# Transformer layers with latent, sparse and dilated attention, memory and feed-forward

A Trainium2 kernel in raw Bass, and a series of changes to it. Each change is traced through the code, then its result is given.

SyncE streams weight pieces into the two halves of `raw`, and GpSimd splits each into a high part `WH` and a low part `WL`. TensorE multiplies them with split activations such as `HH` and `HL` into the PSUM tensors `PA` to `PC`, and ScalarE and VectorE evacuate, normalise and form the next activations in SBUF. A device loop runs `DEPTH` = 2 layers, and a Python loop then adds a "dsa" and a "dil" layer. All order between engines comes from named semaphores, and `Counts` computes almost every wait's threshold from tallies kept per engine. The program is built twice: the first build records in `trips` how much each loop trip adds to every tally, and the second uses those numbers to form thresholds from the loop register.

## The inputs

The reference program's inputs, by name, type and shape:

~~~text
x: float32 [1, 512, 1024]
p: float32 [2, 1, 512, 256]
positions: int32 [1, 512]
g_ffn1_pre: float32 [2, 1024]
w1_gate: float32 [2, 1024, 2816]
w1_up: float32 [2, 1024, 2816]
w1_down: float32 [2, 2816, 1024]
g_ffn1_post: float32 [2, 1024]
g_mix_pre: float32 [2, 1024]
w_in: float32 [2, 1024, 2208]
g_mla_q: float32 [2, 384]
w_mla_uq: float32 [2, 384, 768]
g_mla_kv: float32 [2, 256]
w_mla_ukv: float32 [2, 256, 1024]
w_conv: float32 [2, 3, 256]
w_out: float32 [2, 1024, 1024]
g_mix_post: float32 [2, 1024]
g_ffn2_pre: float32 [2, 1024]
w2_gate: float32 [2, 1024, 2816]
w2_up: float32 [2, 1024, 2816]
w2_down: float32 [2, 2816, 1024]
g_ffn2_post: float32 [2, 1024]
g_ple_pre: float32 [2, 1024]
w_ple_gate: float32 [2, 1024, 1024]
w_ple_proj: float32 [2, 256, 1024]
g_ple_post: float32 [2, 1024]
mem_2: float32 [1, 256, 1024]
positions_2: int32 [1, 512]
l0_norm_mix_2: float32 [1024]
l0_norm_mem_2: float32 [1024]
l0_w_in_2: float32 [1024, 2120]
l0_w_mem_kv_2: float32 [1024, 512]
l0_w_out_2: float32 [1024, 1024]
l0_norm_ffn_2: float32 [1024]
l0_w_gate_up_2: float32 [1024, 5632]
l0_w_down_2: float32 [2816, 1024]
l1_norm_mix_2: float32 [1024]
l1_norm_mem_2: float32 [1024]
l1_w_in_2: float32 [1024, 2560]
l1_w_mem_kv_2: float32 [1024, 512]
l1_w_out_2: float32 [512, 1024]
l1_norm_ffn_2: float32 [1024]
l1_w_gate_up_2: float32 [1024, 5632]
l1_w_down_2: float32 [2816, 1024]
final_norm_2: float32 [1024]
~~~

## The kernel

This version passes the check below. Parts that the changes do not touch are left out, as marked.

~~~python
from contextlib import ExitStack, contextmanager
import numpy as np
import concourse.bass as bass
from concourse import mybir
P = 128
D, S, DEPTH = 1024, 512, 2
KD = D // P
QB = S // P
PLE = 256
HD = 64
FF = 2816
KF = FF // P
QR, KVR = 384, 256
KQ, KKV = QR // P, KVR // P
MH, NOPE, ROPE = 8, 64, 32
MQ = NOPE + ROPE
SBH = 4
MEM = 256
MB = MEM // P
TOPK = min(256, S // 4)
IDXH = 8
EPS = 1e-6
BASE = 10000.0
NEG = -1e30
TAKEN = -3e38
TILES = 8
DOWN = (8, 8, KF - 16)
UP_PIECES, DOWN_PIECES = 2 * KF, 3 * KD
FFN_PIECES = UP_PIECES + DOWN_PIECES
IN_A, IN_DSA, IN_DIL = 18, 18, 20
LAYER_PIECES = 2 * FFN_PIECES + IN_A + MH + KD + 2 + KD
PIECES = DEPTH * LAYER_PIECES + (IN_DSA + 4 + KD + FFN_PIECES) + (IN_DIL + 4 + KD // 2 + FFN_PIECES)
V_POST1, V_POST2, V_PRE_MIX, V_POST_MIX, V_PRE2, V_PRE_PLE, V_POST_PLE, V_NEXT = range(0, 64, 8)
V_MQ, V_MKV, V_CONV = 64, 67, 69
NV = V_CONV + 6
W_FFN0, W_MIX1, W_FFN1, W_FINAL, W_MEM0, W_MEM1, W_FIRST = range(0, 56, 8)
W_INV = 56
NW = W_INV + 3
C_ID, C_TRI, C_ONEN, C_PMLA, C_PFULL, C_PIDX = range(0, 6 * P, P)
NC_F = 6 * P
M_CAUSAL, M_STRICT, M_DIL16, M_BAND = 0, P, 2 * P, 3 * P
NM = 3 * P + QB * S
F32, F32R, BF16, I32 = mybir.dt.float32, mybir.dt.float32r, mybir.dt.bfloat16, mybir.dt.int32
ALU, ACT, AX = mybir.AluOpType, mybir.ActivationFunctionType, mybir.AxisListType
TWO_PI = 2.0 * np.pi
PI_A = float(np.float32(6.28125))
PI_B = float(int((TWO_PI - PI_A) * 2 ** 20) / 2 ** 20)
PI_C = float(TWO_PI - PI_A - PI_B)
ROUND = 12582912.0
class Counts:
    def __init__(self, engine, credit, trips):
        self.e, self.credit, self.trips = engine, credit, trips
        self.items, self.loops, self.calls = {}, [], 0
    def _value(self, s):
        v = self.items.get(s.name, 0)
        for i, per in self.loops:
            if per.get(s.name, 0):
                v = i * per[s.name] + v
        return v
    def full(self, s, k=1):
        self.items[s.name] = self.items.get(s.name, 0) + k
        return self._value(s) + self.credit.get(s.name, 0)
    def room(self, s, k=1):
        self.items[s.name] = self.items.get(s.name, 0) + k
        return self._value(s)
    def now(self, s):
        return self._value(s) + self.credit.get(s.name, 0)
    @contextmanager
    def loop(self, n):
        self.calls += 1
        key = (str(self.e.engine), self.calls)
        self.e.nop(nofuse=True)
        with self.e.Fori(0, n) as i:
            before = dict(self.items)
            self.loops.append((i, self.trips.get(key, {})))
            yield i
            self.loops.pop()
        per = {s: v - before.get(s, 0) for s, v in self.items.items()}
        self.trips[key] = per
        for s, v in per.items():
            self.items[s] = before.get(s, 0) + n * v
def program(nc, A, trips):
    ctx = ExitStack()
    at = [-(-nc.sbuf_base // 32) * 32]
    def region(n):
        o = at[0]
        at[0] += n
        assert at[0] <= nc.sbuf_usable_end, at[0]
        return o
    def sb(name, shape, dt=F32, offset=None):
        n = int(np.prod(shape[1:])) * (2 if dt == BF16 else 4)
        o = region(-(-n // 32) * 32) if offset is None else offset
        return nc.alloc_sbuf_tensor_at(name, list(shape), dt, offset=o)
    KB = 1024
    X = sb("X", [P, KD, S])
    HH = sb("HH", [P, KD, S], F32R)
    HL = sb("HL", [P, KD, S], F32R)
    raw = sb("raw", [P, 2, TILES * P])
    WH = sb("WH", [P, 2, TILES * P], F32R)
    WL = sb("WL", [P, 2, TILES * P], F32R)
    RS = sb("RS", [P, S])
    RY = sb("RY", [P, S])
    YSS = sb("YSS", [P, S])
    SQ = sb("SQ", [P, 2, S])
    T = sb("T", [P, 2, S])
    TLo = region(2 * KB)
    TL = sb("TL", [P, S], offset=TLo)
    Yo = region(16 * KB)
    Y = sb("Y", [P, KD, S], offset=Yo)
    GS, US = Y[:, 0:2], Y[:, 2:4]
# ... lines 111 to 113 left out
    VALL = sb("VALL", [P, DEPTH * NV + NW])
    VL = sb("VL", [P, NV])
# ... lines 116 to 121 left out
    WIT = sb("WIT", [P, QB, IDXH])
    ar = region(88 * KB)
    HIDH = sb("HIDH", [P, KF, S], F32R, offset=ar)
    HIDL = sb("HIDL", [P, KF, S], F32R, offset=ar + KF * 2 * KB)
    PROJ = sb("PROJ", [P, 20, S], offset=ar)
    QM = sb("QM", [P, MH, S], offset=ar + 40 * KB)
# ... lines 128 to 130 left out
    SEL = [sb(f"SEL{b}", [P, (b + 1) * P], BF16, offset=ar + 53 * KB + b * (b + 1) * 128) for b in range(QB)]
    CH = sb("CH", [P, KQ + KKV, S], F32R, offset=ar + 56 * KB)
    CL = sb("CL", [P, KQ + KKV, S], F32R, offset=ar + 66 * KB)
    NH = sb("NH", [P, KD, MEM], F32R, offset=ar + 56 * KB)
    NL = sb("NL", [P, KD, MEM], F32R, offset=ar + 64 * KB)
    KVM = sb("KVM", [P, 4, MEM], offset=ar + 72 * KB)
    VT = sb("VT", [P, 3, QB, 4 * HD], offset=ar + 76 * KB)
    VTM = VT[:, 0:2].rearrange("p a b c -> p (a b c)").rearrange("p (b c) -> p b c", b=QB)
    VMEM = sb("VMEM", [P, MB, 4 * HD], offset=TLo)
    PH = sb("PH", [P, 2, S], F32R, offset=ar + 40 * KB)
    PL = sb("PL", [P, 2, S], F32R, offset=ar + 44 * KB)
    PRAW = sb("PRAW", [P, 2, S], offset=ar + 48 * KB)
    NRAW = sb("NRAW", [P, KD, MEM], offset=Yo)
    PR = sb("PR", [P, 2, 2 * S], offset=Yo)
    PRT = sb("PRT", [P, 2, 2 * S], offset=Yo + 8 * KB)
    SBE = sb("SBE", [P, 2, S], offset=Yo)
    SBL = sb("SBL", [P, 10 * P], offset=Yo + 4 * KB)
    SBW = sb("SBW", [P, 10 * P], offset=Yo + 9 * KB)
    MRAW = sb("MRAW", [P, NM], offset=ar)
    POSI = sb("POSI", [P, 2, S], I32, offset=ar + 20 * KB)
    PA, PB, PC, PD = (ctx.enter_context(nc.psum_tensor(f"ps{x}", [P, 2, S], F32)) for x in "ABCD")
    MS_Y, MS_X = PD[:, 0], PD[:, 1]
    credit = {}
    def sem(name, start=0):
        credit[name] = start
        return ctx.enter_context(nc.semaphore(name))
    landed = [sem("w_landed0"), sem("w_landed1")]
    w_hi = sem("w_hi")
    w_split = sem("w_split", 2)
    piece_used = sem("piece_used", 2)
    consts_in = sem("consts_in")
    consts_ok = sem("consts_ok")
# ... lines 163 to 195 left out
    W_AT = DEPTH * NV
    w_col = lambda c: VALL[:, W_AT + c:W_AT + c + 1]
    v_col = lambda c: VL[:, c:c + 1]
    def mla_rows():
        for h in range(MH):
            for b in range(QB):
                n = (b + 1) * P
                q = QM[0:MQ, h, b * P:(b + 1) * P]
                yield h, q, [(PROJ[0:MQ, h, 0:n], mb[:, M_CAUSAL:M_CAUSAL + P], b * P, 0, n)], \
                    [VTM[:, j, h * HD:(h + 1) * HD] for j in range(b + 1)], slice(b * P, (b + 1) * P)
# ... lines 206 to 227 left out
    def mem_rows(first_q):
        for h in range(4):
            r = slice(64 * (h % 2), 64 * (h % 2) + 64)
            for b in range(QB):
                yield h, PROJ[r, first_q + h // 2, b * P:(b + 1) * P], \
                    [(KVM[r, h // 2, :], None, 0, 0, MEM)], \
                    [VMEM[:, j, h * HD:(h + 1) * HD] for j in range(MB)], slice(b * P, (b + 1) * P)
    RAN = {"mla": lambda: list(mla_rows()), "dsa": lambda: list(dsa_rows()), "dil": lambda: list(dil_rows()),
           "mem_dsa": lambda: list(mem_rows(16)), "mem_dil": lambda: list(mem_rows(18))}
    O_AT = {"mla": 2, "dsa": 0, "dil": 0, "mem_dsa": 6, "mem_dil": 2}
    def score_bank(n):
        return (PA, PB)[n % 2]
    def row_width(row):
        return max(seg[-2] + seg[-1] for seg in row[2])
    def groups(values):
        return [(g, min(4, len(values) - g)) for g in range(0, len(values), 4)]
    def rope_list(which):
        if which == "mla":
            return [(PROJ[:, 17], P, tabM, C_PMLA)] + [(QM[:, h], MQ, tabM, C_PMLA) for h in range(MH)]
        if which == "dsa":
            return [(PROJ[:, c], P, tabI, C_PIDX) for c in range(10, 15)] + \
                [(PROJ[:, c], P, tabF, C_PFULL) for c in range(8)]
        return [(PROJ[:, 6 * g + c], P, tabF, C_PFULL) for g in range(3) for c in range(4)]
# ... lines 251 to 263 left out
    SB_UNITS = [(h, b) for h in range(SBH) for b in reversed(range(QB))]
# ... lines 265 to 269 left out
    def _(sp):
        n = Counts(sp, credit, trips)
        with n.loop(PIECES // 2) as i:
            for j in range(2):
                sp.wait_ge(w_split, n.room(w_split))
                sp.dma_start(raw[:, j], A["w"][bass.ds(2 * i + j, 1)].rearrange("a p n -> p (a n)")).then_inc(landed[j], 16)
        for k in range(KD):
# ... lines 277 to 280 left out
    def _(pool):
# ... lines 282 to 285 left out
        with n.loop(PIECES // 2) as i:
            for j in range(2):
                pool.wait_ge(landed[j], n.full(landed[j], 16))
                pool.wait_ge(piece_used, n.room(piece_used))
                pool.tensor_tensor(WH[:, j], raw[:, j], zero[:, 0:1].broadcast_to([P, TILES * P]), ALU.subtract).then_inc(w_hi, 1)
                pool.wait_ge(w_hi, n.full(w_hi))
                pool.tensor_tensor(WL[:, j], raw[:, j], WH[:, j], ALU.subtract).then_inc(w_split, 1)
    @block.tensor
    def _(pe):
        n = Counts(pe, credit, trips)
        pe.sem_inc(piece_used, 2)
        def piece(slot, out, hi, lo, tiles, start=True, stop=True, chunks_ready=None, cols=(0, P), first_tile=0, done=piece_used):
            for t in range(tiles):
                if chunks_ready:
                    pe.wait_ge(chunks_ready[0], n.full(chunks_ready[0]))
                    pe.wait_ge(chunks_ready[1], n.full(chunks_ready[1]))
                w = slice((first_tile + t) * P + cols[0], (first_tile + t) * P + cols[1])
                pe.matmul(out, WH[:, slot, w], hi[:, t], start=start and t == 0, stop=False)
                pe.matmul(out, WL[:, slot, w], hi[:, t], start=False, stop=False)
                mm = pe.matmul(out, WH[:, slot, w], lo[:, t], start=False, stop=stop and t == tiles - 1)
            if done is not None:
                mm.then_inc(done, 1)
        def ffn(normed=True):
            def up(ready):
                for j in range(2):
                    pe.wait_ge(gu_free, n.room(gu_free))
                    pe.wait_ge(w_split, n.full(w_split))
                    piece(0, PA[:, j], HH, HL, KD, chunks_ready=(hh_ready, hl_ready) if ready and j == 0 else None)
                    pe.wait_ge(w_split, n.full(w_split))
                    piece(1, PB[:, j], HH, HL, KD)
            up(True)
            with n.loop(KF // 2 - 1):
                up(False)
            pe.wait_ge(hid_ready, n.full(hid_ready, KF))
            with n.loop(KD // 2):
                for j in range(2):
                    output_room(normed)
                    for q, tiles in enumerate(DOWN):
                        pe.wait_ge(w_split, n.full(w_split))
                        piece((3 * j + q) % 2, PC[:, j], HIDH[:, 8 * q:], HIDL[:, 8 * q:], tiles, q == 0, q == 2)
            if normed:
                mean_square_y()
        def output_room(normed):
            if normed:
                pe.wait_ge(ysq_ready, n.room(ysq_ready))
            else:
                pe.wait_ge(x_ready, n.full(x_ready) - 2)
        def mean_square_y():
            pe.wait_ge(yss_step, n.full(yss_step, KD))
            pe.matmul(MS_Y, onen, YSS[:], start=True, stop=True).then_inc(ms_ready, 1)
        def stream_squares():
            n.full(x_ready, KD)
            squares(KD)
        def squares(k, width=S, out=MS_X):
            for i in range(k):
                pe.wait_ge(sq_ready, n.full(sq_ready))
                pe.matmul(out[:, 0:width], onen, SQ[:, i % 2, 0:width],
                          start=i == 0, stop=i == k - 1).then_inc(sq_used, 1)
        def project(pieces, rest=0):
            def pair(ready):
                for j in range(2):
                    pe.wait_ge(pj_done, n.room(pj_done))
                    pe.wait_ge(w_split, n.full(w_split))
                    piece(j, PA[:, j], HH, HL, KD, chunks_ready=(hh_ready, hl_ready) if ready and j == 0 else None)
            pair(True)
            with n.loop(pieces // 2 - 1):
                pair(False)
        def to_tokens(which):
# ... lines 354 to 356 left out
            for v, (src, dst) in enumerate(v_list(which)):
                pe.wait_ge(vt_done, n.room(vt_done))
                bank = PC[:, v % 2]
                for b, s in enumerate(src):
                    t = pe.transpose(bank[:, b * P:(b + 1) * P], s, ident)
                t.then_inc(vt_ready, 1)
        def stick_breaking():
            def z(u):
                h, b = SB_UNITS[u]
                r = slice(64 * (h % 2), 64 * (h % 2) + 64)
                if u >= QB:
                    pe.wait_ge(w_ready, w_base + u - QB + 1)
                pe.matmul(sb_bank(b), PROJ[r, 2 + h // 2, b * P:(b + 1) * P], PROJ[r, h // 2, b * P:S], start=True, stop=False)
                pe.matmul(sb_bank(b)[:, 0:P], identb[:], mb[:, M_STRICT:M_STRICT + P], start=False, stop=True).then_inc(z_ready, 1)
            def r(u):
                h, b = SB_UNITS[u]
# ... lines 373 to 395 left out
        def mla_heads():
# ... lines 397 to 400 left out
            with n.loop(MH // 2):
                for j in range(2):
                    pe.wait_ge(mla_done, n.room(mla_done))
                    pe.wait_ge(w_split, n.full(w_split))
                    piece(j, PA[0:MQ, j], CH, CL, KQ, cols=(0, MQ), done=None)
                    piece(j, PC[:, j], CH[:, KQ:], CL[:, KQ:], KKV, first_tile=KQ)
        def turn(which):
            pe.wait_ge(vt_done, n.now(vt_done))
            pe.wait_ge(pt_done, n.now(pt_done))
            for v, (src, rows, tab, perm) in enumerate(rope_list(which)):
                pe.wait_ge(rot_done, n.room(rot_done))
                j = v % 2
                pe.matmul(PC[0:rows, j], cf[0:rows, perm:perm + rows], src[0:rows], start=True, stop=True).then_inc(rot_ready, 1)
        def attend(which):
            rows = RAN[which]()
            pe.wait_ge(rot_done, n.now(rot_done))
            pe.wait_ge(vt_done, n.now(vt_done))
            pe.wait_ge(ol_ready, n.now(ol_ready))
            exp_base, out_base = n.now(p_exp), n.now(ol_ready)
            turned = 0
            def scores(i):
                h, q, segs, values, cols = rows[i]
                if i >= 2:
                    pe.wait_ge(p_exp, exp_base + i - 1)
                bank = score_bank(i)
                for k, seg in enumerate(segs):
                    qa, key, mask, at_mask, at_key, w = (q, *seg) if q is not None else seg
                    mm = pe.matmul(bank[:, at_key // S, at_key % S:at_key % S + w], qa, key, start=at_key % S == 0,
                                   stop=mask is None, skip_group_check=True)
                    if mask is not None:
                        o = bank[:, at_mask // S, at_mask % S:at_mask % S + mask.shape[-1]]
                        mm = pe.matmul(o, identb[:], mask, start=False, stop=True, skip_group_check=True)
                mm.then_inc(s_ready, 1)
            def weigh(i):
                nonlocal turned
                h, q, segs, values, cols = rows[i]
                pe.wait_ge(p_norm, n.full(p_norm))
                for g, m in groups(values):
                    pe.wait_ge(pt_done, n.room(pt_done))
                    for b in range(m):
                        t = pe.transpose(PC[:, turned % 2, b * P:(b + 1) * P], PR[:, i % 2, (g + b) * P:(g + b + 1) * P], ident)
                    t.then_inc(pt_ready, 1)
                    turned += 1
                if i % 8 == 0 and i >= 16:
                    pe.wait_ge(ol_ready, out_base + i // 8 - 1)
                pe.wait_ge(pt_done, n.now(pt_done))
                o = PD[64 * (h % 2):64 * (h % 2) + 64, (h // 2) % 2, cols]
                for b, v in enumerate(values):
                    mm = pe.matmul(o, v, PRT[:, i % 2, b * P:(b + 1) * P], start=b == 0, stop=b == len(values) - 1,
                                   skip_group_check=True)
                mm.then_inc(pv_done, 1)
            for i in range(len(rows) + 1):
                if i < len(rows):
                    scores(i)
                if i > 0:
                    weigh(i - 1)
            n.full(p_exp, len(rows))
            n.full(ol_ready, len(rows) // 8)
        def out_projection(normed=True):
            pe.wait_ge(ol_ready, n.now(ol_ready))
            pe.wait_ge(pt_done, n.now(pt_done))
# ... lines 462 to 467 left out
                mean_square_y()
        def memory_heads():
            squares(KD, MEM, out=PB[:, 0])
            pe.wait_ge(ch_ready, n.full(ch_ready, KD))
            pe.wait_ge(cl_ready, n.full(cl_ready, KD))
            for c in range(4):
                pe.wait_ge(pj_done, n.room(pj_done))
                pe.wait_ge(w_split, n.full(w_split))
                piece(c % 2, PA[:, c % 2, 0:MEM], NH, NL, KD)
            to_tokens("mem")
        pe.wait_ge(consts_ok, 1)
        squares(KD)
        with n.loop(DEPTH):
            ffn()
            stream_squares()
            project(IN_A)
            to_tokens("sb")
            stick_breaking()
            n.full(ol_ready, 4)
            mla_heads()
            pe.wait_ge(mla_done, n.now(mla_done))
            turn("mla")
            to_tokens("mla")
            pe.wait_ge(key_shared, n.full(key_shared))
            attend("mla")
            out_projection()
            stream_squares()
            ffn()
            stream_squares()
            pe.wait_ge(p_ready, n.full(p_ready, 2))
            for m in range(KD):
                pe.wait_ge(pj_done, n.room(pj_done))
                if m % 4 == 0:
                    pe.wait_ge(w_split, n.full(w_split))
                piece(m // 4, PA[:, m % 2], PH, PL, 2, first_tile=2 * (m % 4), done=piece_used if m % 4 == 3 else part_done)
            project(KD)
            n.room(ysq_ready, KD)
            mean_square_y()
            stream_squares()
        for kind in ("dsa", "dil"):
            project(IN_DSA if kind == "dsa" else IN_DIL)
            memory_heads()
            turn(kind)
            to_tokens(kind)
            if kind == "dsa":
                pe.wait_ge(vt_done, n.room(vt_done))
                for b in range(QB):
                    t = pe.transpose(PC[:, 0, b * P:(b + 1) * P], PROJ[:, 15, b * P:(b + 1) * P], ident)
                t.then_inc(vt_ready, 1)
                pe.wait_ge(rot_done, n.now(rot_done))
                base = n.now(lr_ready)
                for i in range((QB - 1) * IDXH):
                    b, h = 1 + i // IDXH, i % IDXH
                    r = slice(64 * (h % 2), 64 * (h % 2) + 64)
                    if i >= 2:
                        pe.wait_ge(lr_ready, base + i - 1)
                    pe.matmul(PA[:, i % 2, 0:(b + 1) * P], PROJ[r, 10 + h // 2, b * P:(b + 1) * P], PROJ[r, 14, 0:(b + 1) * P],
                              start=True, stop=True).then_inc(lg_ready, 1)
                pe.wait_ge(sel_ready, n.full(sel_ready, QB))
            attend(kind)
            attend("mem_" + kind)
            if kind == "dsa":
                out_projection(False)
            else:
                pe.wait_ge(ol_ready, n.now(ol_ready))
                pe.wait_ge(pt_done, n.now(pt_done))
                with n.loop(KD // 4):
                    for j in range(4):
                        output_room(False)
                        if j % 2 == 0:
                            pe.wait_ge(w_split, n.full(w_split))
                        piece(j // 2, PC[:, j % 2], HH, HL, 4, first_tile=4 * (j % 2), done=piece_used if j % 2 else part_done)
            squares(KD)
            ffn(False)
            squares(KD)
    @block.scalar
    def _(act):
        n = Counts(act, credit, trips)
        def load(dst, src, s):
            act.dma_start(dst, src).then_inc(s, 16)
        act.sem_inc(ysq_ready, 2)
        act.sem_inc(vt_done, 2)
        load(X[:], A["x"], consts_in)
# ... lines 551 to 555 left out
        def rstd(src, out, size, ready, extra=0.0, w=S):
            act.activation(TL[:, 0:w], src[:, 0:w], ACT.Ln, scale=-1.0 / size, bias=epsc[:, 0:1]).then_inc(act_step, 1)
            act.wait_ge(act_step, n.full(act_step))
            act.activation(out[:, 0:w], TL[:, 0:w], ACT.Exp, scale=-0.5, bias=0.0 if not extra else lnsc[:, 0:1]).then_inc(ready, 1)
        def pre_norm(gain, first=False):
            for k in range(KD):
                if not first:
                    act.wait_ge(x_ready, n.full(x_ready))
                if gain is not None:
                    act.activation(HH[:, k], X[:, k], ACT.Copy, scale=gain(k)).then_inc(hh_ready, 1)
                act.wait_ge(sq_used, n.room(sq_used))
                act.activation(SQ[:, k % 2], X[:, k], ACT.Square).then_inc(sq_ready, 1)
            act.wait_ge(sq_used, n.now(sq_used))
            rstd(MS_X, RS, D, rs_ready)
        def residual(gain, layer=None):
            act.wait_ge(ms_ready, n.full(ms_ready))
            if layer is not None:
                act.nop(nofuse=True)
                load(PRAW[:], A["p"][bass.ds(layer, 1)].rearrange("a p c n -> p (a c) n"), p_in)
            rstd(MS_Y, RY, D, ry_ready)
            pre_norm(gain)
        def squares(chunks, bank, size, out, extra=0.0, w=S):
            for k, c in enumerate(chunks):
                act.wait_ge(sq_used, n.room(sq_used))
                act.activation(SQ[:, k % 2, 0:w], c, ACT.Square).then_inc(sq_ready, 1)
            act.wait_ge(sq_used, n.now(sq_used))
            rstd(bank, out, size, rc_ready, extra, w)
        def ffn(normed=True):
            with n.loop(KF // 2) as i:
                for j in range(2):
                    act.wait_ge(gs_ready, n.full(gs_ready))
                    act.activation(GS[:, j], GS[:, j], ACT.Silu).then_inc(sg_ready, 1)
                    act.wait_ge(hf_ready, n.full(hf_ready))
                    act.nop(nofuse=True)
                    act.activation(HIDH[:, bass.ds(2 * i + j, 1)].rearrange("p a n -> p (a n)"), US[:, j], ACT.Copy).then_inc(hidh_ready, 1)
            n.full(piece_used, UP_PIECES)
            if not normed:
                n.full(piece_used, DOWN_PIECES)
                return
            with n.loop(KD // 2) as i:
                for j in range(2):
                    output(i, j, PC[:, j], 3)
        def output(i, j, src, pieces):
            act.wait_ge(piece_used, n.full(piece_used, pieces))
            act.nop(nofuse=True)
            act.activation(Y[:, bass.ds(2 * i + j, 1)].rearrange("p a n -> p (a n)"), src, ACT.Copy)
            act.wait_ge(yss_step, n.room(yss_step))
            act.activation(SQ[:, j], src, ACT.Square).then_inc(ysq_ready, 1)
        def to_tokens(which):
            for v, (src, dst) in enumerate(v_list(which)):
                act.wait_ge(vt_ready, n.full(vt_ready))
                bank = PC[:, v % 2, 0:len(src) * P].rearrange("p (b c) -> p b c", c=P)
                act.activation(dst, bank, ACT.Copy).then_inc(vt_done, 1)
# ... lines 609 to 618 left out
            def weight(u):
                h, b = SB_UNITS[u]
                act.wait_ge(e_ready, n.full(e_ready))
                if u >= QB and u % QB == 0:
                    act.wait_ge(sbo_ready, n.full(sbo_ready))
                act.activation(SBW[:, sb_at(b):sb_at(b) + sb_w(b)], sb_bank(b), ACT.Exp).then_inc(w_ready, 1)
# ... lines 625 to 632 left out
        def attend(which):
            rows = RAN[which]()
            used_base, turned = n.now(pv_done), 0
            for i in range(len(rows) + 1):
                if i < len(rows):
                    w = row_width(rows[i])
                    act.wait_ge(nm_ready, n.full(nm_ready))
                    src = score_bank(i)[:, :].rearrange("p a n -> p (a n)")[:, 0:w]
                    act.activation(PR[:, i % 2, 0:w], src, ACT.Exp, bias=stat[:, i % 2, 0:1],
                                   accum_out=stat[:, i % 2, 1:2]).then_inc(p_exp, 1)
                if i > 0:
                    k = i - 1
                    h, values = rows[k][0], rows[k][3]
                    if k >= 2:
                        act.wait_ge(pv_done, used_base + k - 1)
                    for g, m in groups(values):
                        act.wait_ge(pt_ready, n.full(pt_ready))
                        act.activation(PRT[:, k % 2, g * P:(g + m) * P], PC[:, turned % 2, 0:m * P], ACT.Copy).then_inc(pt_done, 1)
                        turned += 1
                    if i % 8 == 0:
                        act.wait_ge(pv_done, used_base + i)
                        act.activation(HH[:, O_AT[which] + h // 2], PD[:, (h // 2) % 2], ACT.Copy).then_inc(oh_ready, 1)
            n.full(pv_done, len(rows))
        def table(tab):
            for t in range(2):
                act.wait_ge(tab_arg, n.full(tab_arg))
                act.activation(tab[:, t], tab[:, t], ACT.Sin).then_inc(tab_ok, 1)
        act.wait_ge(consts_ok, 1)
        table(tabM)
        pre_norm(lambda k: w_col(W_FIRST + k), first=True)
        with n.loop(DEPTH) as layer:
            act.wait_ge(vec_ok, n.full(vec_ok))
            ffn()
            residual(lambda k: v_col(V_PRE_MIX + k))
            n.full(piece_used, IN_A)
            act.wait_ge(pj_done, n.full(pj_done, IN_A))
            to_tokens("sb")
# ... lines 670 to 675 left out
            for c in range(KQ + KKV):
                act.activation(CH[:, c], PROJ[:, 12 + c], ACT.Copy, scale=v_col(V_MQ + c)).then_inc(ch_ready, 1)
            n.full(piece_used, MH)
            to_tokens("mla")
            attend("mla")
            with n.loop(KD // 2) as i:
                for j in range(2):
                    output(i, j, PC[:, j], 1)
# ... lines 684 to 687 left out
            act.activation(PH[:], PRAW[:], ACT.Copy).then_inc(p_ready, 1)
            n.full(piece_used, 2 + KD)
            n.full(pj_done, KD)
            with n.loop(KD // 2) as i:
                for j in range(2):
                    act.wait_ge(pj_done, n.full(pj_done))
                    act.activation(T[:, j], T[:, j], ACT.Sigmoid).then_inc(sg_ready, 1)
                    act.wait_ge(yb_ready, n.full(yb_ready))
                    act.wait_ge(yss_step, n.room(yss_step))
                    act.nop(nofuse=True)
                    act.activation(SQ[:, j], Y[:, bass.ds(2 * i + j, 1)].rearrange("p a n -> p (a n)"), ACT.Square).then_inc(ysq_ready, 1)
            residual(lambda k: v_col(V_NEXT + k))
        for kind in ("dsa", "dil"):
            pieces = IN_DSA if kind == "dsa" else IN_DIL
            n.full(piece_used, pieces + 4)
            act.wait_ge(pj_done, n.full(pj_done, pieces))
            load(NRAW[:], A["mem"], mem_in)
            table(tabF)
            if kind == "dsa":
                table(tabI)
            act.wait_ge(mem_in, n.full(mem_in, 16))
            squares([NRAW[:, k] for k in range(KD)], PB[:, 0], D, YSS, w=MEM)
            for k in range(KD):
                act.activation(NH[:, k], NRAW[:, k], ACT.Copy, scale=w_col((W_MEM0 if kind == "dsa" else W_MEM1) + k)).then_inc(ch_ready, 1)
            n.full(pj_done, 4)
            to_tokens("mem")
            to_tokens(kind)
            if kind == "dsa":
                act.wait_ge(vt_ready, n.full(vt_ready))
                act.activation(WIT[:], PC[:, 0].rearrange("p (b c) -> p b c", c=P)[:, :, 0:IDXH],
                               ACT.Copy, scale=float(IDXH ** -0.5 * HD ** -0.5)).then_inc(vt_done, 1)
                for i in range((QB - 1) * IDXH):
                    w = (2 + i // IDXH) * P
                    act.wait_ge(lg_ready, n.full(lg_ready))
                    act.wait_ge(lr_used, n.room(lr_used))
                    act.activation(T[:, i % 2, 0:w], PA[:, i % 2, 0:w], ACT.Relu).then_inc(lr_ready, 1)
            attend(kind)
            attend("mem_" + kind)
            act.wait_ge(piece_used, n.full(piece_used, KD if kind == "dsa" else KD // 2))
            pre_norm(lambda k: w_col((W_FFN0 if kind == "dsa" else W_FFN1) + k))
            ffn(False)
            pre_norm((lambda k: w_col(W_MIX1 + k)) if kind == "dsa" else None)
    @block.vector
    def _(dve):
        n = Counts(dve, credit, trips)
        for s in (yss_step, gu_free, pj_done, mla_done, rot_done, lr_used):
            dve.sem_inc(s, credit[s.name])
        dve.sem_inc(sq_used, 2)
        dve.sem_inc(pt_done, 2)
        def step(ins):
            ins.then_inc(dve_step, 1)
            dve.wait_ge(dve_step, n.full(dve_step))
        def low_part(k, gain):
            dve.wait_ge(hh_ready, n.full(hh_ready))
            dve.scalar_tensor_tensor(out=HL[:, k], in0=X[:, k], scalar=gain(k), in1=HH[:, k],
                                     op0=ALU.mult, op1=ALU.subtract).then_inc(hl_ready, 1)
            n.full(hl_ready)
        def residual(post, gain):
            dve.wait_ge(ry_ready, n.full(ry_ready))
            for k in range(KD + 1):
                if k < KD:
                    step(dve.scalar_tensor_tensor(out=T[:, k % 2], in0=Y[:, k], scalar=v_col(post + k), in1=RY[:],
                                                  op0=ALU.mult, op1=ALU.mult))
                    dve.tensor_tensor(X[:, k], X[:, k], T[:, k % 2], ALU.add).then_inc(x_ready, 1)
                if k > 0:
                    low_part(k - 1, gain)
        def plain_residual(per, gain):
            with n.loop(KD // 2) as i:
                for j in range(2):
                    if per[j]:
                        dve.wait_ge(piece_used, n.full(piece_used, per[j]))
                    else:
                        dve.wait_ge(part_done, n.full(part_done))
                    x = X[:, bass.ds(2 * i + j, 1)].rearrange("p a n -> p (a n)")
                    dve.tensor_tensor(x, x, PC[:, j], ALU.add).then_inc(x_ready, 1)
# ... lines 763 to 765 left out
        def clear_sum():
            step(dve.memset(YSS[:], 0.0))
        def add_squares(j):
            dve.wait_ge(ysq_ready, n.full(ysq_ready))
            dve.tensor_tensor(YSS[:], YSS[:], SQ[:, j], ALU.add).then_inc(yss_step, 1)
            dve.wait_ge(yss_step, n.full(yss_step))
        def ffn(normed=True):
            dve.wait_ge(rs_ready, n.full(rs_ready))
            with n.loop(KF // 2) as i:
                for j in range(2):
                    dve.wait_ge(piece_used, n.full(piece_used))
                    dve.tensor_tensor(GS[:, j], PA[:, j], RS[:], ALU.mult).then_inc(gs_ready, 1)
                    dve.wait_ge(piece_used, n.full(piece_used))
                    dve.tensor_tensor(US[:, j], PB[:, j], RS[:], ALU.mult).then_inc(gu_free, 1)
                    dve.wait_ge(gu_free, n.full(gu_free))
                    dve.wait_ge(sg_ready, n.full(sg_ready))
                    dve.tensor_tensor(US[:, j], US[:, j], GS[:, j], ALU.mult).then_inc(hf_ready, 1)
                    dve.wait_ge(hidh_ready, n.full(hidh_ready))
                    m = bass.ds(2 * i + j, 1)
                    dve.tensor_tensor(HIDL[:, m].rearrange("p a n -> p (a n)"), US[:, j],
                                      HIDH[:, m].rearrange("p a n -> p (a n)"), ALU.subtract).then_inc(hid_ready, 1)
            if normed:
                n.full(piece_used, DOWN_PIECES)
                outputs()
        def outputs():
            clear_sum()
            with n.loop(KD // 2):
                for j in range(2):
                    add_squares(j)
        def evacuate(first, count, scale=1.0):
            with n.loop(count // 2) as i:
                for j in range(2):
                    dve.wait_ge(piece_used, n.full(piece_used))
                    dve.scalar_tensor_tensor(out=PROJ[:, bass.ds(2 * i + (first + j), 1)].rearrange("p a n -> p (a n)"), in0=PA[:, j],
                                             scalar=scale, in1=RS[:], op0=ALU.mult, op1=ALU.mult).then_inc(pj_done, 1)
# ... lines 801 to 814 left out
        def low_of(src, c):
            dve.wait_ge(oh_ready, n.full(oh_ready))
            dve.tensor_tensor(HL[:, c], src, HH[:, c], ALU.subtract).then_inc(ol_ready, 1)
# ... lines 818 to 838 left out
        def mla_heads():
# ... lines 840 to 844 left out
            with n.loop(MH // 2) as i:
                for j in range(2):
                    dve.wait_ge(piece_used, n.full(piece_used))
                    m = bass.ds(2 * i + j, 1)
                    one = lambda t, r, mm: t[r, mm].rearrange("p a n -> p (a n)")
# ... lines 850 to 853 left out
        def share_key():
            dve.wait_ge(rot_done, n.now(rot_done))
            dve.wait_ge(mla_done, n.now(mla_done))
            for h in range(MH):
                ins = dve.tensor_copy(PROJ[NOPE:MQ, h], PROJ[NOPE:MQ, 17])
            ins.then_inc(key_shared, 1)
        def attend(which):
            rows = RAN[which]()
            for i in range(len(rows) + 1):
                if i < len(rows):
                    dve.wait_ge(s_ready, n.full(s_ready))
                    src = score_bank(i)[:, :].rearrange("p a n -> p (a n)")[:, 0:row_width(rows[i])]
                    dve.tensor_reduce(stat[:, i % 2, 0:1], src, AX.X, ALU.max, negate=True).then_inc(nm_ready, 1)
                if i > 0:
                    k = i - 1
                    w = row_width(rows[k])
                    dve.wait_ge(p_exp, n.full(p_exp))
                    step(dve.reciprocal(stat[:, k % 2, 2:3], stat[:, k % 2, 1:2]))
                    dve.tensor_scalar(PR[:, k % 2, 0:w], PR[:, k % 2, 0:w], stat[:, k % 2, 2:3], None, ALU.mult).then_inc(p_norm, 1)
                    if i % 8 == 0:
                        h = rows[k][0]
                        low_of(PD[:, (h // 2) % 2], O_AT[which] + h // 2)
# ... lines 876 to 924 left out
        with n.loop(DEPTH) as layer:
# ... lines 926 to 956 left out
            with n.loop(KD // 2) as i:
                for j in range(2):
                    m = bass.ds(2 * i + j, 1)
                    dve.wait_ge(piece_used, n.full(piece_used))
                    dve.tensor_tensor(T[:, j], PA[:, j], RS[:], ALU.mult).then_inc(pj_done, 1)
                    dve.wait_ge(sg_ready, n.full(sg_ready))
# ... lines 963 to 966 left out
        for kind in ("dsa", "dil"):
# ... lines 968 to 980 left out
            for c in range(4):
                dve.wait_ge(piece_used, n.full(piece_used))
                dve.tensor_tensor(KVM[:, c], PA[:, c % 2, 0:MEM], YSS[:, 0:MEM], ALU.mult).then_inc(pj_done, 1)
            dve.wait_ge(tab_ok, n.full(tab_ok, 4 if kind == "dsa" else 2))
            turn(kind)
            if kind == "dsa":
# ... lines 987 to 1019 left out
def tiles(w, m, width=P):
    return w[:, m * P:m * P + width].reshape(-1, P, width).transpose(1, 0, 2)
def weight_stream(a):
    out = np.zeros((PIECES, P, TILES, P), np.float32)
    at = 0
    def put(*parts):
        nonlocal at
        t = 0
        for w in parts:
            out[at, :, t:t + w.shape[1], :w.shape[2]] = w
            t += w.shape[1]
        at += 1
    def ffn(gate, up, down):
        for m in range(KF):
            put(tiles(gate, m))
            put(tiles(up, m))
        for m in range(KD):
            t = tiles(down, m)
            for q in range(3):
                put(t[:, 8 * q:8 * q + DOWN[q]])
# ... lines 1040 to 1078 left out
    for m in range(4):
        put(tiles(a["l0_w_mem_kv_2"], m))
    wo = a["l0_w_out_2"][np.concatenate([cols, np.arange(768, 1024)])]
    for m in range(KD):
        put(tiles(wo, m))
    gu = a["l0_w_gate_up_2"]
    ffn(gu[:, :FF], gu[:, FF:], a["l0_w_down_2"])
    for m in range(IN_DIL):
        put(tiles(a["l1_w_in_2"], m))
    for m in range(4):
        put(tiles(a["l1_w_mem_kv_2"], m))
    for m in range(0, KD, 2):
        put(tiles(a["l1_w_out_2"], m), tiles(a["l1_w_out_2"], m + 1))
    gu = a["l1_w_gate_up_2"]
    ffn(gu[:, :FF], gu[:, FF:], a["l1_w_down_2"])
    assert at == PIECES, (at, PIECES)
    return out.reshape(PIECES, P, TILES * P)
def vectors(a, inv):
    cols = lambda g: np.asarray(g).reshape(-1, P).T
    out = []
    for l in range(DEPTH):
        nxt = a["g_ffn1_pre"][l + 1] if l + 1 < DEPTH else a["l0_norm_mix_2"]
        out += [cols(a[k][l]) for k in ("g_ffn1_post", "g_ffn2_post", "g_mix_pre", "g_mix_post", "g_ffn2_pre", "g_ple_pre", "g_ple_post")]
        out += [cols(nxt), cols(a["g_mla_q"][l]), cols(a["g_mla_kv"][l])]
        out += [cols(a["w_conv"][l, k]) for k in range(3)]
    out += [cols(a[k]) for k in ("l0_norm_ffn_2", "l1_norm_mix_2", "l1_norm_ffn_2", "final_norm_2", "l0_norm_mem_2", "l1_norm_mem_2")]
    out += [cols(a["g_ffn1_pre"][0]), inv]
    return np.ascontiguousarray(np.concatenate(out, 1))
def lay_out(a):
    chunks = lambda x: np.ascontiguousarray(x.T.reshape(-1, P, x.shape[0]).transpose(1, 0, 2))
    cf, inv, masks = constants()
    p = a["p"][:, 0]
    return {"x": chunks(a["x"][0]), "w": weight_stream(a), "vec": vectors(a, inv), "cf": cf, "mask": masks,
            "pos": np.ascontiguousarray(np.broadcast_to(a["positions"], (P, S))),
            "pos2": np.ascontiguousarray(np.broadcast_to(a["positions_2"], (P, S))),
            "mem": chunks(a["mem_2"][0]), "p": np.stack([chunks(p[l]) for l in range(DEPTH)])}
def build(arrays, trips):
    import concourse.bacc as bacc
    nc = bacc.Bacc("TRN2", target_bir_lowering=False, num_devices=1)
    A = {k: nc.dram_tensor(f"in_{k}", v.shape, mybir.dt.from_np(v.dtype), kind="ExternalInput").ap() for k, v in arrays.items()}
    A["out"] = nc.dram_tensor("out_0", (KD, P, S), F32, kind="ExternalOutput").ap()
    program(nc, A, trips)
    return nc
def kernel(**inputs):
    from concourse.bass_utils import run_bass_kernel_spmd
    arrays = lay_out({k: np.asarray(v) for k, v in inputs.items()})
    trips = {}
    build(arrays, trips)
    nc = build(arrays, trips)
    r = run_bass_kernel_spmd(nc, [{f"in_{k}": v for k, v in arrays.items()}], core_ids=[0])
    out = r.results[0]["out_0"]
    return np.ascontiguousarray(out.reshape(D, S).T).reshape(1, S, D)
~~~

## The check

Each version is built for the chip and then run in the instruction-level simulator with its race detector on. The run must end, and the outputs must be finite and agree with the reference within bounds. A version can fail by a data race (a PSUM bank conflict among them), a semaphore race, a deadlock, NaN or inf, wrong values, a read of memory that it has not written, or a refusal by the build. The simulator fills memory that was never written with NaN and refuses most reads of bytes that still belong to an earlier tile.

## Change 1, to the kernel above

~~~diff
--- before.py
+++ after.py
@@ -1112,19 +1112,18 @@
             "pos": np.ascontiguousarray(np.broadcast_to(a["positions"], (P, S))),
             "pos2": np.ascontiguousarray(np.broadcast_to(a["positions_2"], (P, S))),
             "mem": chunks(a["mem_2"][0]), "p": np.stack([chunks(p[l]) for l in range(DEPTH)])}
-def build(arrays, trips):
-    import concourse.bacc as bacc
-    nc = bacc.Bacc("TRN2", target_bir_lowering=False, num_devices=1)
+def build(nc, arrays, trips):
     A = {k: nc.dram_tensor(f"in_{k}", v.shape, mybir.dt.from_np(v.dtype), kind="ExternalInput").ap() for k, v in arrays.items()}
     A["out"] = nc.dram_tensor("out_0", (KD, P, S), F32, kind="ExternalOutput").ap()
     program(nc, A, trips)
-    return nc
 def kernel(**inputs):
+    import concourse.bacc as bacc
     from concourse.bass_utils import run_bass_kernel_spmd
     arrays = lay_out({k: np.asarray(v) for k, v in inputs.items()})
     trips = {}
-    build(arrays, trips)
-    nc = build(arrays, trips)
+    for _ in range(2):
+        nc = bacc.Bacc("TRN2", target_bir_lowering=False, num_devices=1)
+        build(nc, arrays, trips)
     r = run_bass_kernel_spmd(nc, [{f"in_{k}": v for k, v in arrays.items()}], core_ids=[0])
     out = r.results[0]["out_0"]
     return np.ascontiguousarray(out.reshape(D, S).T).reshape(1, S, D)
~~~

The change moves the creation of the `Bacc` object out of `build` into a two-pass loop in `kernel`, and `build` now takes `nc` and returns nothing. Two things are to be checked: whether the `trips` entries recorded by the first pass reach the second under the same keys, and whether each pass fills its own fresh `nc`, with the second one given to `run_bass_kernel_spmd`.

`trips = {}` is created once in `kernel`, before `for _ in range(2):`, and the same dictionary goes to `build` and on to `program` on both passes. Each engine's program makes its own `Counts`, whose `calls` starts at 0 and rises by one per loop, so the key `(str(self.e.engine), self.calls)` depends only on the engine and the order of its loops. On SyncE the only loop before the output counts `w_split` twice per trip. Pass one stores 2 under key number 1, and pass two reads it back and forms waits `2 * i + 1` and `2 * i + 2`. Inner keys are semaphore names, which are the literal strings given to `sem`. The entries therefore carry over.

`nc = bacc.Bacc(...)` stands inside the loop body, so each pass declares its `in_` tensors, `out_0`, buffers and semaphores on an empty object. `build` fills the `nc` it receives, and nothing uses a return value. After the loop, `nc` names the object of the second pass, the one built with complete trip counts, and `run_bass_kernel_spmd` takes that one.

Verdict: it passes the check.

Result: the version passed the check.

## Change 2, to the kernel above

~~~diff
--- before.py
+++ after.py
@@ -69,7 +69,6 @@
     def loop(self, n):
         self.calls += 1
         key = (str(self.e.engine), self.calls)
-        self.e.nop(nofuse=True)
         with self.e.Fori(0, n) as i:
             before = dict(self.items)
             self.loops.append((i, self.trips.get(key, {})))
~~~

The change removes the `nop(nofuse=True)` that `Counts.loop` issued on the engine before each `Fori`. Two things are to be checked: whether a wait issued just before a loop, such as that on `hid_ready` in the tensor engine's `ffn`, is met before the first body instruction runs and is not repeated wrongly per trip, and whether the register-based values from `_value` match the semaphore counts on every trip.

The deleted `nop` had no wait and no `then_inc`. The Trainium skill's page "PSUM — Partial Sum Buffer" says that a nop runs on the sequencer, which waits only for earlier instructions to be dispatched, so it never stood for a completion. In TensorE's `ffn`, `pe.wait_ge(hid_ready, n.full(hid_ready, KF))` is written ahead of the `Fori` in the same instruction stream. VectorE raises `hid_ready` in 11 trips of 2, which is `KF` = 22, and the first body matmul reads `HIDH` behind that wait. The threshold is formed before the inner loop register is appended to `self.loops`, and `hid_ready` only rises, so a test repeated on a later trip would also hold.

`self.calls += 1` and `key` precede the deleted line, so keys are unchanged. `_value` adds `i * per` for each open loop. One `up` counts `w_split` four times: 4 from `up(True)` plus 10 trips of 4 give 44 = `UP_PIECES`. The down loop counts 6 in each of 4 trips, 24 = `DOWN_PIECES`. No tally included the `nop`, so thresholds and increments agree on every trip.

Verdict: it passes the check.

Result: the version passed the check.

## Change 3, to the kernel above

~~~diff
--- before.py
+++ after.py
@@ -723,7 +723,7 @@
                     act.activation(T[:, i % 2, 0:w], PA[:, i % 2, 0:w], ACT.Relu).then_inc(lr_ready, 1)
             attend(kind)
             attend("mem_" + kind)
-            act.wait_ge(piece_used, n.full(piece_used, KD if kind == "dsa" else KD // 2))
+            n.full(piece_used, KD if kind == "dsa" else KD // 2)
             pre_norm(lambda k: w_col((W_FFN0 if kind == "dsa" else W_FFN1) + k))
             ffn(False)
             pre_norm((lambda k: w_col(W_MIX1 + k)) if kind == "dsa" else None)
~~~

The change replaces ScalarE's wait on `piece_used` after `attend("mem_" + kind)` with the bare count `n.full(piece_used, ...)`. Two things are to be checked: whether `pre_norm`'s `x_ready` waits ensure that each `X[:, k]` is final before ScalarE reads it, and whether every output-projection matmul that reads `HH` has finished before `pre_norm` writes new values into `HH[:, k]`.

VectorE's `plain_residual` adds `PC[:, j]` into one chunk of `X` and ends it with `.then_inc(x_ready, 1)`. `pre_norm` runs `act.wait_ge(x_ready, n.full(x_ready))` once per `k`, so ScalarE reads `X[:, k]` only after that chunk's add. This place holds.

`HH` is a different matter. For "dsa", which comes first, `attend` leaves its results in `HH` from chunk 0, and the output projection takes `KD` = 8 pieces, one per output chunk. Each runs `piece`, whose matmuls read `hi[:, t]` from `t` = 0, so all eight outputs read `HH[:, 0]`. `x_ready` for `k` = 0 says that output 0 left TensorE and was added. `output_room(False)` waits for `x_ready` minus 2, so output 1, into `PC[:, 1]`, may run during that add.

ScalarE then issues `act.activation(HH[:, k], X[:, k], ACT.Copy, scale=gain(k))` for `k` = 0, ahead of its `sq_used` wait. With `piece_used` only counted, nothing orders this write after output 1's matmuls on `HH[:, 0]`. It is a race on `HH`, and later outputs could contract the feed-forward's input instead of the attention result.

Verdict: it fails with a data race.

Result: the version failed with a data race.

~~~text
RaceCondition: Single-core race (core 0)
WRITE(HH_50) without proper synchronization with prior op READ(HH_50) which is PE instruction #10115, but this WRITE is only synchronized with PE instructions through #10113.
Prior Instruction I-3635 :  PE Matmult out=[dt.float32@psC_set+512:[[1024, 128], [1, 512]]] in=[dt.float32r@HH_50_set:[[4096, 128], [1, 512]], dt.float32r@WL_54_set+1024:[[2048, 128], [1, 128]]] start_tensor_calc=False stop_tensor_calc=False tile_size=(128, 128) tile_position=(0, 0) 
Current Instruction I-7102 : ACT Activation wait:S[x_ready]>=65 out=[dt.float32r@HH_50_set:[[4096, 128], [1, 512]]] in=[dt.float32@X_49_set:[[4096, 128], [1, 512]], 0, dt.float32@VALL_65_set+150:[[209, 128], [1, 1]], 0] func=ActivationFunctionType.Copy  update:S[hh_ready]++1
~~~

## Change 4, on top of change 1

~~~diff
--- before.py
+++ after.py
@@ -69,7 +69,6 @@
     def loop(self, n):
         self.calls += 1
         key = (str(self.e.engine), self.calls)
-        self.e.nop(nofuse=True)
         with self.e.Fori(0, n) as i:
             before = dict(self.items)
             self.loops.append((i, self.trips.get(key, {})))
~~~

The change drops the unfused `nop` that `Counts.loop` placed ahead of every `Fori`, in the version where `kernel` creates `nc` for each `build`. Two things are to be checked: whether the `trips` keys and per-trip counts agree between the two builds, and whether a wait standing directly before a loop, such as that on `rs_ready` in the vector engine's `ffn`, takes effect once, ahead of the body.

Each build calls `program`, which makes a new `Counts` per engine with `calls` at 0 and meets the loops in the same Python order. The key is formed before the deleted line, from the engine and `calls`, so a fresh `nc` changes neither. The `nop` passed through neither `full` nor `room`. In VectorE's `ffn`, one trip counts `piece_used` 4 times and `gu_free`, `sg_ready` and `hidh_ready` twice each. Pass one records these, and pass two multiplies them by `i`. Over `KF // 2` = 11 trips `piece_used` gains 44 = `UP_PIECES`.

`dve.wait_ge(rs_ready, n.full(rs_ready))` is written before `with n.loop(KF // 2) as i:` and is counted there once, so `rs_ready` has no share in the inner trip. ScalarE raises it with the write of `RS` in `rstd`, and the body's first use, `GS[:, j], PA[:, j], RS[:]`, follows the wait in VectorE's stream. By the Trainium skill's page "PSUM — Partial Sum Buffer" a nop is sequencer work and no completion signal, so its absence loosens nothing. `rs_ready` never falls, so the threshold stays met through all 11 trips.

Verdict: it passes the check.

Result: the version passed the check.
